# A change to a kernel

A Trainium2 kernel in raw Bass. Each change is traced through the code before it is run; then its result is given, and at the end why.

## The inputs

From the reference program:

~~~python
D_MODEL = 1024
BATCH = 1
SEQ = 256
DEPTH = 1
HEAD_DIM = 64
BRANCH_WIDTH = D_MODEL // 2
N_BRANCH = 3
CONV_WIDTH = BRANCH_WIDTH
CONV_K = 3
FOX_HEADS = BRANCH_WIDTH // HEAD_DIM
SWA_HEADS = BRANCH_WIDTH // HEAD_DIM
SWA_KV_HEADS = 2
SWA_GROUP = SWA_HEADS // SWA_KV_HEADS
WINDOW = 128
BLOCK = 128
N_BUCKETS = 32
MAX_DISTANCE = WINDOW
MEM_LEN = 256
X_HEADS = 4
X_HEAD_DIM = D_MODEL // X_HEADS
_FF_RAW = -(-8 * D_MODEL // 3)
D_FF = -(-_FF_RAW // 256) * 256
IN_COLS = (3 * CONV_WIDTH + 3 * FOX_HEADS * HEAD_DIM + FOX_HEADS
           + (SWA_HEADS + 2 * SWA_KV_HEADS) * HEAD_DIM + N_BRANCH * D_MODEL)
RMS_EPS = 1e-6
NEG_INF = -1e30
HG_HEADS = 8
HG_KEY_DIM = 128
HG_VAL_DIM = D_MODEL // HG_HEADS
HG_KEY = HG_HEADS * HG_KEY_DIM
HG_VAL = HG_HEADS * HG_VAL_DIM
HG_CHUNK = 64
SG_GROUPS = 8
SG_GROUP_DIM = 64
SG_WIDTH = SG_GROUPS * SG_GROUP_DIM
SG_CHUNK = 128
FFN_HIDDEN = ((8 * D_MODEL // 3 + 255) // 256) * 256
PLE_DIM = 256
EPS = 1e-6
def setup_inputs(seed=0):
    out = dict(first_inputs(seed))
    for name, value in second_inputs(seed + 1).items():
        if name != "x":
            out[name + "_2"] = value
    return out
def setup_inputs(seed=0):
    import zlib
    import numpy as np
    out = dict(_drawn_inputs(seed))
    spreads = {}
    factors = {'sink': 7.578,
     'xattn_norm_g': 4.187,
     'mem_norm_g': 2.726,
     'hg_norm_2': 2.713,
     'sg_ln_g_2': 2.677,
     'sg_ln_b_2': 5.68}
    for name, (base, spread) in spreads.items():
        noise = np.random.default_rng([zlib.crc32(name.encode()), seed]).standard_normal(out[name].shape)
        drawn = base * np.exp(spread * noise) if base else spread * noise
        out[name] = jnp.asarray(drawn.astype(out[name].dtype))
    for name, factor in factors.items():
        out[name] = (out[name] * factor).astype(out[name].dtype)
    return out
~~~

## The kernel

This version passes the check below. Parts that the changes do not touch are left out, as marked.

~~~python
import numpy as np
import concourse.bass as bass
from concourse import mybir
F32 = mybir.dt.float32
F32R = mybir.dt.float32r
U8 = mybir.dt.uint8
ALU = mybir.AluOpType
ACT = mybir.ActivationFunctionType
X_AXIS = mybir.AxisListType.X
P = 128
T = 256
EPS = 1e-6
# ... lines 13 to 28 left out
def constants():
    i = np.arange(P)
    ident = np.eye(P, dtype=np.float32)
# ... lines 32 to 54 left out
class Signal:
    def __init__(self, nc, name):
        self.sem, self.n, self.at = nc.alloc_semaphore(name), 0, {}
        self.counted = False
    def up(self, what):
        self.n += 1
        assert self.at.get(what, self.n) == self.n, what
        self.at[what] = self.n
        return self.sem, 1
    def on(self, what):
        return self.sem, self.at[what] if self.counted else 1
    def restart(self):
        self.n, self.counted = 0, True
class Count:
    def then_inc(self, *_):
        return self
# ... lines 71 to 75 left out
def build(nc, d, out):
    def at(name, shape, dt, kb):
        return nc.alloc_sbuf_tensor_at(name, shape, dt, offset=BASE + int(kb * KB))
# ... lines 79 to 86 left out
    HA = pair("ha", 8, 72)
    GC = at("gc", [P, P], F32, 88)
    ident = at("ident", [P, P], F32, 88.5)
# ... lines 90 to 95 left out
    zero = sc[:, 0:1]
    epsc = sc[:, 1:2]
    eps4 = sc[:, 2:3]
    X = at("xres", [P, 8, T], F32, 96)
# ... lines 100 to 121 left out
    bias = at("bias", [P, 8, 256], F32, 128)
# ... lines 123 to 168 left out
    ho = at("ho", [P, 4, T], F32, 140)
    hs = at("hs", [P, 4, T], F32, 144)
    hr = at("hr", [P, 4, T], F32, 148)
    ML = pair("ml", 8, 104)
    mtmp = [at(f"mtmp{i}", [P, 4, T], F32, 128 + 4 * i) for i in range(2)]
# ... lines 174 to 181 stand in the diff
    sinkc = sc[:, 8:16]
    fb = sc[0:16, 16:17]
    sel = sc[0:16, 40:64]
    lbc = sc[:, 100:116]
    lbm = sc[:, 116:132]
# ... lines 187 to 191 left out
    banks = [nc.alloc_psum_tensor(f"ps{i}", [P, 1024], F32) for i in range(4)]
    Sb = [banks[2][:, 0:512], banks[2][:, 512:1024]]
    Tb, Ob = banks[3][:, 0:512], banks[3][:, 512:1024]
    scratch = nc.dram_tensor("rel_rows", [8, 16, 384], F32)
    scr = scratch.ap()
# ... lines 197 to 202 stand in the diff
        return R[:, :].unsqueeze(1).broadcast_to([P, nm, T])
    def g_col(name, k):
        return GC[:, G_AT[name] + k:G_AT[name] + k + 1]
    s_id, s_m, s_x = sem("ld_ident"), [sem("ld_mem0"), sem("ld_mem1")], [sem("ld_x0"), sem("ld_x1")]
    s_g0, s_g, s_rb, s_m3, s_sink, s_fb, s_mk = (sem(f"ld_{n}") for n in (
        "gain0", "gain", "relb", "m3", "sink", "fbias", "masks"))
    s_small, s_scr, s_bias, s_x2 = (sem(f"ld_{n}") for n in ("small", "rows", "bias", "x_again"))
    s_ws, s_bsb, s_lng, s_lnb, s_p, s_out = (sem(f"ld_{n}") for n in ("ws", "bsb", "lng", "lnb", "p", "out"))
# ... lines 211 to 215 left out
    unit_done, half_done = signal("pe_unit"), signal("pe_half")
    pe_turn, pe_sum, pe_score, pe_val = (signal(f"pe_{n}") for n in ("turn", "sum", "score", "value"))
    hi_done, a_split, a_evac, a_stat, a_soft, a_mix = (signal(f"act_{n}") for n in (
        "hi", "split", "evac", "stat", "soft", "mix"))
    lo_done, v_split, v_evac, v_stat, v_soft, v_mix = (signal(f"dve_{n}") for n in (
        "lo", "split", "evac", "stat", "soft", "mix"))
    p_mix = signal("pool_mix")
    units, U, loaded, fills, ring = [], {}, [], [0] * RAW, []
# ... lines 224 to 236 left out
        for k0 in range(0, nk_total, step):
# ... lines 238 to 243 left out
        for k0 in range(0, nk_total, 4):
# ... lines 245 to 257 left out
    for k0 in (0, 4):
        parts = []
        for kk in range(4):
# ... lines 261 to 322 left out
    def whole(name):
        return unit_done.on(("unit", U[name][-1][0]))
    def half(name, j):
        return half_done.on((name, 0)) if j == 0 else whole(name)
# ... lines 327 to 331 left out
    def sync(e):
        def fetch(n):
# ... lines 334 to 338 left out
            for where, src in parts:
                e.dma_start(where(raw[n % RAW][:, 0:nk * ncol]), src).then_inc(s_raw[n % RAW], 16)
# ... lines 341 to 346 left out
        e.dma_start(ident[:, :], d["c_big"][:, 0:128]).then_inc(s_id, 16)
# ... lines 348 to 365 left out
        for i, (u, _, _) in enumerate(U["fq"]):
# ... lines 367 to 372 left out
        for g in range(8):
            e.dma_start(bias[16 * g:16 * g + 16, :, :],
# ... lines 375 to 408 left out
        for k in range(2):
            fetch_for_pair(e, fetch, "wa", k)
        e.wait_ge(*v_split.on(("ao", 1, 1)))
        e.dma_start(p_tm[:, :, :], d["p_2"].rearrange("a b (t p) n -> p (a b t) n", p=P)).then_inc(s_p, 16)
        fetch_for("wo0", "wo1", "ple0", "wo2", "wo3")
# ... lines 414 to 424 stand in the diff
            fetch(U[f"{name}{i}"][k][0] + 2 + RAW)
    def tensor(e):
        def weights(n):
            parts, nk, ncol = units[n]
            _, h, l = slots(n)
            view = "p (k n) -> p k n"
            return h.rearrange(view, k=nk), l.rearrange(view, k=nk)
        def arrived(n):
            e.wait_ge(*lo_done.on(n))
        def unit(name, i, H, s, ready=None, free=None, K=8, nm=4, width=P, off=0):
            n, k0, nk = U[name][i]
            wh, wl = weights(n)
            hi_x, lo_x = H[0], H[1]
            ps = banks[s]
            if free is not None:
                e.wait_ge(*free)
            arrived(n)
            tiles = [(m, kk) for kk in range(nk) for m in range(nm)]
# ... lines 443 to 445 left out
            for at_, (m, kk) in enumerate(tiles):
                k = k0 + kk
                if ready is not None and ready(k) != last_wait and m == 0:
                    last_wait = ready(k)
                    e.wait_ge(*last_wait)
                for j, (a, b) in enumerate(((wh, hi_x), (wh, lo_x), (wl, hi_x))):
                    mm = e.matmul(ps[0:width, m * T:(m + 1) * T], a[:, kk, m * width:(m + 1) * width], b[:, off + k, :],
                                  start=k == 0 and j == 0 and m % 2 == 0, stop=k == K - 1 and j == 2,
                                  skip_group_check=True)
                if at_ == len(tiles) - 1:
                    mm.then_inc(*unit_done.up(("unit", n)))
                elif k == K - 1 and m == 1:
                    mm.then_inc(*half_done.up((name, 0)))
        def piece(name, H, s, ready=None, free=None, K=8, last=False):
            last_wait = None
            for n, k0, nk in U[name]:
                wh, wl = weights(n)
                if free is not None and k0 == 0:
                    e.wait_ge(*free)
# ... lines 465 to 468 left out
                for m, kk in tiles:
                    k = k0 + kk
                    if ready is not None and ready(k) != last_wait and m == 0:
                        last_wait = ready(k)
                        e.wait_ge(*last_wait)
                    c, at_ = slice(m * P, (m + 1) * P), 512 * m
                    e.matmul(banks[s][:, at_:at_ + 512], wh[:, kk, c], H[2][:, :, k, :], start=k == 0, stop=False,
                             skip_group_check=True)
                    mm = e.matmul(banks[s][:, at_ + T:at_ + 512], wl[:, kk, c], H[0][:, k, :], start=False,
                                  stop=k == K - 1, skip_group_check=True)
                    if last and m == 0 and k == K - 1:
                        mm.then_inc(*half_done.up((name, 0)))
                mm.then_inc(*unit_done.up(("unit", n)))
        def linear(name, H, s, ready=None, free=None, between=None, K=8, **kw):
            for i in range(len(U[name])):
                unit(name, i, H, s, ready, free if i == 0 else None, K, **kw)
                if between is not None:
                    between(i)
        def both(names, H, ss, ready=None, frees=(None, None), between=None, K=8, **kw):
# ... lines 488 to 492 left out
        def unit_tm(name, i, H, s, free=None, ncol=512):
            n, k0, nk = U[name][i]
            wh, wl = weights(n)
            if free is not None:
                e.wait_ge(*free)
# ... lines 498 to 504 left out
            mm.then_inc(*unit_done.up(("unit", n)))
        def turn(name, src, s, g, free):
            if free is not None:
                e.wait_ge(*free)
            for k in range(4):
                for t_ in range(2):
                    mm = e.transpose(banks[s][:, k * T + t_ * P:k * T + t_ * P + P],
                                     src[:, t_, (4 * g + k) * P:(4 * g + k + 1) * P], ident[:, :])
                if k % 2:
                    mm.then_inc(*pe_turn.up((name, g, k // 2)))
        def rows_of(name, s, free):
            e.wait_ge(*free)
            for t_ in range(2):
                e.wait_ge(*v_stat.on(("diag", name, t_)))
                mm = e.matmul(banks[s][:, t_ * P:(t_ + 1) * P], ones[:, :], n_tm[:, 0, t_ * P:(t_ + 1) * P],
                              start=t_ == 0, stop=True, skip_group_check=True)
            mm.then_inc(*pe_sum.up(f"rows {name}"))
        def column_sums(name, buf, s, free, n, ready):
            e.wait_ge(*free)
            for k in range(n):
                if k % 2 == 0:
                    e.wait_ge(*ready(k // 2))
                mm = e.matmul(banks[s][:, 0:T], ones[:, :], buf[:, k, :], start=k == 0, stop=k == n - 1)
            mm.then_inc(*pe_sum.up(("sums", name)))
        def paired(names, H, ss, ready, frees):
            for i in range(2):
                e.wait_ge(*frees[i])
                arrived(U[names[i]][0][0])
            last_wait = None
            for k in range(8):
                if ready(k) != last_wait:
                    last_wait = ready(k)
                    e.wait_ge(*last_wait)
                for i in range(2):
                    n, _, _ = U[names[i]][0]
                    wh, wl = weights(n)
                    for m in range(2):
                        c, at_ = slice(m * P, (m + 1) * P), 512 * m
                        e.matmul(banks[ss[i]][:, at_:at_ + 512], wh[:, k, c], H[2][:, :, k, :], start=k == 0, stop=False,
                                 skip_group_check=True)
                        mm = e.matmul(banks[ss[i]][:, at_ + T:at_ + 512], wl[:, k, c], H[0][:, k, :], start=False,
                                      stop=k == 7, skip_group_check=True)
                    if k == 7:
                        mm.then_inc(*unit_done.up(("unit", n)))
        def sums_and_ple(name, s, free, i, ps, ready, ple_free):
            n, _, _ = U[f"ple{i}"][0]
# ... lines 551 to 561 stand in the diff
            e.wait_ge(*v_stat.on(("folded", name)))
            summed(0)
            summed(1)
            arrived(n)
            e.wait_ge(*ready)
            e.wait_ge(*ple_free)
            part(0)
            for k in (6, 7):
# ... lines 570 to 577 stand in the diff
                e.matmul(banks[3][:, 0:P], ones[:, :], ones[:, :], start=True, stop=True)
        e.wait_ge(*v_stat.on("constants"))
        keep_busy(8)
        e.wait_ge(s_g0, 32)
        e.wait_ge(s_id, 16)
        e.transpose(banks[3][:, 512:528], g_tm[0:16, :], ident[0:16, 0:16]).then_inc(*pe_turn.up("gains a"))
# ... lines 584 to 588 left out
        n, _, _ = U["fq"][0]
        wh, wl = weights(n)
        e.wait_ge(*a_split.on(("x", 0)))
        e.wait_ge(*hi_done.on(n))
        for j, (a, b) in enumerate(((wh, HA[0]), (wh, HA[1]), (wl, HA[0]))):
# ... lines 594 to 597 left out
            for k in range(2):
                for m in range(4):
                    mm = e.matmul(banks[0][:, m * T:(m + 1) * T], a[:, k, m * P:(m + 1) * P], b[:, k, :],
                                  start=k == 0 and j == 0 and m % 2 == 0, stop=False, skip_group_check=True)
        mm.then_inc(*unit_done.up(("unit", n)))
        e.wait_ge(s_x[1], 16)
        turn("x", x_tm, 2, 1, None)
        unit("fq", 1, HA, 0, x_ready)
# ... lines 606 to 608 left out
        unit("fq", 2, HA, 0, x_ready)
        rows_of("x", 3, v_stat.on("bt"))
        unit("fq", 3, HA, 0, x_ready)
        e.wait_ge(s_g, 16 * 11)
        e.wait_ge(*v_stat.on("gains a"))
        e.transpose(banks[3][:, 512:512 + G_N], g_tm[0:G_N, :], ident[0:G_N, 0:G_N]).then_inc(*pe_turn.up("gains b"))
        linear("fk", HA, 1, None, v_split.on(("x", 1)))
# ... lines 616 to 623 left out
        def scores(i):
# ... lines 625 to 633 left out
            if i == 0:
                e.wait_ge(*v_evac.on("fk"))
                e.wait_ge(*a_evac.on(("fv", 1)))
# ... lines 637 to 647 left out
            if w:
                mm = e.matmul(S[:, P:P + T], cA[b][:, P:T], cB[b][:, 0:T], start=False, stop=True,
                              skip_group_check=True)
            mm.then_inc(*pe_score.up(("attn", i)))
        def probs(i):
# ... lines 653 to 658 left out
            mm.then_inc(*pe_turn.up(("attn", i)))
        def values(i):
# ... lines 661 to 665 left out
            if i == 8:
                e.wait_ge(*a_evac.on(("sv", 1)))
            if i % 2 == 0 and i >= 2:
                e.wait_ge(*v_split.on(("y", i - 1)))
            e.matmul(Ob[row, 0:T], val[:, 0, c:c + 64], PT[i % 2][:, 0:T], start=True, stop=False,
                     skip_group_check=True)
            e.matmul(Ob[row, P:T], val[:, 1, c:c + 64], PT[i % 2][:, T:T + P], start=False, stop=True,
                     skip_group_check=True).then_inc(*pe_val.up(("attn", i)))
# ... lines 674 to 683 left out
        n, _, _ = U["skv"][0]
        wh, wl = weights(n)
        e.wait_ge(*v_evac.on("fg"))
        arrived(n)
        for k in range(8):
            for j, (a, b) in enumerate(((wh, HA[0]), (wh, HA[1]), (wl, HA[0]))):
                e.matmul(banks[0][:, 0:T], a[:, k, 0:P], b[:, k, :], start=k == 0 and j == 0, stop=k == 7 and j == 2,
                         skip_group_check=True)
        for t_ in range(2):
            for k in range(8):
                for j, (a, b) in enumerate(((wh, HA[0]), (wh, HA[1]), (wl, HA[0]))):
                    mm = e.matmul(banks[0][:, 512 + t_ * P:640 + t_ * P], b[:, k, t_ * P:(t_ + 1) * P],
                                  a[:, k, P:2 * P], start=k == 0 and j == 0, stop=k == 7 and j == 2,
                                  skip_group_check=True)
        mm.then_inc(*unit_done.up(("unit", n)))
        attention(1)
        linear("cc", HA, 1, None, v_evac.on("sq"), lambda i: attention(2 + i))
        e.wait_ge(*a_evac.on(("sv", 1)))
        linear("cu", HA, 0, None, v_evac.on("sk"), lambda i: attention(4 + i))
        linear("cb", HA, 1, None, v_evac.on("cc"), lambda i: attention(6 + i))
        for g in range(6):
            free = v_evac.on(("cu", "cb")[g]) if g < 2 else v_evac.on(f"gate{g - 2}")
# ... lines 706 to 787 left out
        def ffn(b, ss, ready, free_of, sums_bank, sums_free, name):
            for i in range(PIECES):
# ... lines 790 to 795 left out
                if b == "a" and i == 3:
# ... lines 797 to 800 left out
                    mm.then_inc(*pe_turn.up("ws"))
# ... lines 802 to 810 left out
        for i in range(4):
            free = (v_evac.on("ag9"), v_evac.on("au9"), v_stat.on(("ad", 0)), v_stat.on(("ad", 1)))[i]
# ... lines 813 to 833 left out
        def mix_values(i):
# ... lines 835 to 837 left out
            e.wait_ge(*a_evac.on((f"zi{i}", 1)))
            e.wait_ge(*(a_evac.on(("zv", 1)) if i == 0 else v_evac.on("bo")))
# ... lines 840 to 886 left out
        for m in range(4):
            for c in range(2):
                for u in range(2):
                    mm = e.matmul(banks[3][64 * u:64 * u + 64, m * T + c * P:m * T + c * P + P],
                                  zv[:, c, (2 * m + u) * 64:(2 * m + u) * 64 + 64], wsT[:, 2 * m + u, :], start=True,
                                  stop=True, skip_group_check=True)
        mm.then_inc(*pe_sum.up("spatial"))
        unit("fb1", 1, HA, 0)
        linear("zg1", HA, 1, None, a_mix.on(("sig", 1, 0)))
        linear("gb0", HA, 0, None, a_mix.on(("sig", 1, 1)), lambda i: mixer(1, 1 + i))
        linear("gb1", HA, 1, None, v_mix.on(("zg", 1)), lambda i: mixer(1, 3 + i))
        linear("wb0", BO, 0, lambda k: v_split.on("bo"), a_stat.on(("tanh", "gb0")), lambda i: mixer(1, 5), K=4)
        linear("wb1", BO, 1, None, a_stat.on(("tanh", "gb1")), lambda i: mixer(1, 6), K=4)
        linear("ga0", HA, 0, None, v_evac.on("wb0"), lambda i: mixer(1, 7 + i))
        linear("ga1", HA, 1, None, v_evac.on("wb1"), lambda i: mixer(1, 9 + i))
        def ao_ready(k):
            return v_split.on(("ao", k // 4, k % 4 // 2))
        unit("wa0", 0, AO, 0, ao_ready, a_stat.on(("tanh", "ga0")))
        mixer(1, 11)
        unit("wa1", 0, AO, 1, ao_ready, a_stat.on(("tanh", "ga1")))
        unit("wa0", 1, AO, 0, ao_ready)
        unit("wa1", 1, AO, 1, ao_ready)
# ... lines 909 to 912 left out
        for k in range(2):
            for t_ in range(2):
                mm = e.transpose(banks[0][:, k * T + t_ * P:k * T + t_ * P + P], p_tm[:, t_, k * P:(k + 1) * P],
                                 ident[:, :])
        mm.then_inc(*pe_turn.up("p"))
# ... lines 918 to 926 left out
        def x_ready_at(name):
            return lambda k: v_split.on((name, k if k < 2 else k // 2 + 1))
        ffn("b", (1, 3, 2, 0), x_ready_at("wo"), free_b, 0, a_evac.on(("pp", 0)), "ffn2")
        for i in range(4):
            free = (v_evac.on("bg9"), v_evac.on("bu9"), v_evac.on(("down", 0)), v_evac.on(("down", 1)))[i]
# ... lines 932 to 950 stand in the diff
        h = LEVEL[n]
        return a_mix.on(("am", i, n, w)) if h in (0, 64, 128) else v_mix.on(("am", i, n, w))
    def scalar(e):
        def hi(n):
            if n >= len(units):
                return
            r, h, _ = slots(n)
# ... lines 958 to 960 left out
            elif ring.index(n) >= SPLIT:
                e.wait_ge(*unit_done.on(("unit", ring[ring.index(n) - SPLIT])))
            e.activation(h, r, ACT.Copy).then_inc(*hi_done.up(n))
        def hi_for(*names):
            for name in names:
                for u, _, _ in U[name]:
                    hi(u + 2)
        def tables(name):
            e.preload_act_table_set(name)
        def scaled_hi(name, H_, g, src2, gain):
            for k in range(2):
                mm = e.activation(H_[0][:, 2 * g + k, :], src2(k), ACT.Copy, scale=gain(2 * g + k))
            mm.then_inc(*a_split.up((name, g)))
        def norm_hi(name, H_, gname, s, g, js=(0, 1)):
            for j in js:
                e.wait_ge(*pe_turn.on((name, g, j)))
                scaled_hi(name, H_, 2 * g + j, lambda k: banks[s][:, (2 * j + k) * T:(2 * j + k + 1) * T],
                          lambda c: g_col(gname, c))
        def rs_tm(name, src, col):
# ... lines 980 to 983 left out
            e.activation(sc[:, col:col + 2], sc[:, col:col + 2], ACT.Ln, bias=epsc,
                         scale=1.0 / 1024).then_inc(*a_stat.up(("ln", name)))
            e.wait_ge(*a_stat.on(("ln", name)))
            e.activation(sc[:, col:col + 2], sc[:, col:col + 2], ACT.Exp, bias=zero,
                         scale=-0.5).then_inc(*a_stat.up(("rs", name)))
        def evac_tm(name, s, dst, col=None):
            e.wait_ge(*whole(name))
            for t_ in range(2):
                e.activation(dst(t_), banks[s][:, t_ * 512:t_ * 512 + 512], ACT.Copy,
                             scale=1.0 if col is None else sc[:, col + t_:col + t_ + 1]).then_inc(*a_evac.up((name, t_)))
        def squares(name, src, buf, ready, scale_of=None):
            for g in range(4):
                e.wait_ge(*ready(g))
# ... lines 997 to 1002 left out
        def inverse_root(name, R, src, ready, scale=1.0 / 1024, bias=epsc):
            e.wait_ge(*ready)
            e.activation(R, src, ACT.Ln, bias=bias, scale=scale).then_inc(*a_stat.up(("ln", name)))
            e.wait_ge(*a_stat.on(("ln", name)))
            e.activation(R, R, ACT.Exp, bias=zero, scale=-0.5).then_inc(*a_stat.up(("r", name)))
# ... lines 1008 to 1027 left out
        e.wait_ge(*v_stat.on("lb zero"))
        e.activation(lbm, lbm, ACT.Exp, bias=zero).then_inc(*a_stat.up("lb"))
# ... lines 1030 to 1040 left out
        e.activation(cA[1][:, :], cA[1][:, :], ACT.Exp, bias=zero[0:16, :], scale=-1.0).then_inc(*a_stat.up("f exp"))
        e.wait_ge(*a_stat.on("f exp"))
        e.activation(cA[1][:, :], cA[1][:, :], ACT.Ln, bias=1.0).then_inc(*a_stat.up("f log"))
        def softmax(i):
# ... lines 1045 to 1047 left out
            if kind != "fox":
                e.activation(mx[:, 4:6], mx[:, 0:2], ACT.Exp, bias=sinkc[:, h:h + 1]).then_inc(*a_soft.up(("sink", i)))
# ... lines 1050 to 1052 left out
        def probs(i):
            e.wait_ge(*pe_turn.on(("attn", i)))
            if i >= 2:
                e.wait_ge(*pe_val.on(("attn", i - 2)))
            e.activation(PT[i % 2][:, :], Tb[:, 0:384], ACT.Copy).then_inc(*a_soft.up(("pt", i)))
        def y_hi(i):
# ... lines 1059 to 1063 left out
            e.activation(YH[:, y, :], Ob[:, 0:T], ACT.Copy).then_inc(*a_split.up(("y", i)))
# ... lines 1065 to 1072 left out
        e.wait_ge(*whole("skv"))
        for t_ in range(2):
            e.activation(sv[:, t_, :], banks[0][:, 512 + t_ * P:640 + t_ * P], ACT.Copy,
                         scale=sc[:, 22 + t_:23 + t_]).then_inc(*a_evac.up(("sv", t_)))
# ... lines 1077 to 1084 left out
        e.activation(YH[:, 0:4, :], cc[:, :, :], ACT.Copy).then_inc(*a_split.up("conv"))
        for i in range(6):
# ... lines 1087 to 1092 left out
            e.activation(gi, gi, ACT.Tanh, bias=zero, scale=0.5).then_inc(*a_stat.up(("gate", i)))
# ... lines 1094 to 1237 left out
        def mix_out(i):
            for j in range(2):
# ... lines 1240 to 1242 left out
                e.activation(hr[:, prs[j], :], hr[:, prs[j], :], ACT.Exp, bias=zero,
                             scale=-0.5).then_inc(*a_mix.up(("hr", i, j)))
# ... lines 1245 to 1248 left out
        def half_sigmoids(i, j):
            k_, g_ = ((kf, Pf), (kb, Pb))[j]
# ... lines 1251 to 1265 left out
        def half_logs(i, j):
            g_, l_, x_ = ((Pf, Qt[0], Xf), (Pb, Qt[1], Xb))[j]
# ... lines 1268 to 1306 left out
        for k, (u, _, _) in enumerate(U["zu"]):
            slot(u, 0, 2 + k)
        for t_ in range(2):
            e.activation(zv[:, t_, :], banks[3][:, t_ * 512:(t_ + 1) * 512], ACT.Gelu).then_inc(*a_evac.up(("zv", t_)))
        e.wait_ge(*whole("zu"))
        e.activation(zu[:, :, :], wide(banks[0][:, :]), ACT.Gelu).then_inc(*a_evac.up("zu"))
# ... lines 1313 to 1317 left out
        def tanh_zg(i):
            e.wait_ge(*whole(f"zg{i}"))
            if i:
                e.wait_ge(*v_mix.on(("q", 1)))
            e.activation(zt[:, :, :], wide(banks[1][:, :]), ACT.Tanh, bias=zero, scale=0.5).then_inc(
# ... lines 1323 to 1336 left out
        e.activation(var, var, ACT.Ln, bias=epsc).then_inc(*a_stat.up("zv ln"))
        e.wait_ge(*a_stat.on("zv ln"))
        e.activation(var, var, ACT.Exp, bias=zero, scale=-0.5).then_inc(*a_stat.up("zv r"))
# ... lines 1340 to 1353 left out
        e.activation(BO[0][:, :, :], bo[:, :, :], ACT.Copy).then_inc(*a_split.up("bo"))
        tanh_zg(1)
        def tanh_gate(name, gi, s):
            e.wait_ge(*whole(name))
            e.activation(gi, wide(banks[s][:, :]), ACT.Tanh, bias=zero, scale=0.5).then_inc(*a_stat.up(("tanh", name)))
# ... lines 1359 to 1365 left out
        for k, (u, _, _) in enumerate(U["ga0"]):
# ... lines 1367 to 1379 left out
        for i in range(2):
            for j in range(2):
                k0 = 4 * i + 2 * j
                e.wait_ge(*v_stat.on(("merged2", i, j)))
                e.activation(ML[0][:, k0:k0 + 2, :], mtmp[i][:, 2 * j:2 * j + 2, :], ACT.Copy,
                             scale=0.5).then_inc(*a_split.up(("ml", i, j)))
        def evac_pieces(name, square_name, piece, ss, before):
# ... lines 1387 to 1390 left out
            for g in range(3):
# ... lines 1392 to 1394 left out
                e.wait_ge(*whole(f"{piece}{g}"))
                e.activation(mix[:, 2 * g:2 * g + 2, :], split_sums(ss[g])[1], ACT.Copy).then_inc(*a_evac.up((name, g)))
            square(4)
            before(3)
            for m in range(2):
                e.wait_ge(*(half_done.on((f"{piece}3", 0)) if m == 0 else whole(f"{piece}3")))
                e.activation(mix[:, 6 + m, :], split_sums(ss[3])[1][:, m, :], ACT.Copy).then_inc(*a_evac.up((name, 3, m)))
            for m in range(2):
                square(6 + m, 1)
        def wo_before(g):
            if g == 0:
                hi_for("wo0", "wo1")
            elif g == 1:
                hi(U["ple0"][0][0] + 2)
                e.wait_ge(*pe_turn.on("p"))
                e.activation(PL[0][:, :, :], wide(banks[0][:, 0:512]), ACT.Copy).then_inc(*a_split.up("p"))
            else:
                hi_for(f"wo{g}")
        def bd_before(g):
            if g == 2:
                hi(U["ple1"][0][0] + 2)
            hi_for(f"bd{g}")
            if g == 0:
                tables("natural_log_exp_and_others")
        def add_normed(name, split_name, s, gain):
            inverse_root(name, Rm[:, :], banks[s][:, 0:T], pe_sum.on(("sums", name)))
            for g, (k, n) in enumerate(ROW_BLOCKS):
                e.wait_ge(*v_stat.on((split_name, g)))
                for k_ in range(k, k + n):
                    mm = e.activation(HA[0][:, k_, :], X[:, k_, :], ACT.Copy, scale=gain(k_))
# ... lines 1425 to 1431 stand in the diff
        ffn("b", "ffn2", lambda g: v_stat.on(("wo", g + 1)), 0, (1, 3, 2, 0))
        evac_pieces("down", "post ffn", "bd", (2, 0, 2, 0), bd_before)
# ... lines 1434 to 1455 stand in the diff
                hi(U[f"{name}{i}"][k][0] + 2)
    def vector(e):
        def lo(n):
            if n >= len(units):
                return
# ... lines 1461 to 1463 left out
        def lo_for(*names):
            for name in names:
                for u, _, _ in U[name]:
# ... lines 1467 to 1477 left out
        def split_lo(what, hi, lo_, src, scale=1.0):
            e.wait_ge(*a_split.on(what))
            if scale == 1.0:
                e.tensor_tensor(lo_, src, hi.bitcast(F32), ALU.subtract).then_inc(*v_split.up(what))
            else:
                e.scalar_tensor_tensor(out=lo_, in0=src, scalar=scale, in1=hi.bitcast(F32), op0=ALU.mult,
                                       op1=ALU.subtract).then_inc(*v_split.up(what))
        def diagonal(name, col):
            e.wait_ge(*a_stat.on(("rs", name)))
            for t_ in range(2):
                e.tensor_scalar(n_tm[:, 0, t_ * P:(t_ + 1) * P], ident[:, :], sc[:, col + t_:col + t_ + 1], None,
# ... lines 1489 to 1492 left out
        def evac(name, s, dst, R, scale=None, mark=True):
            e.wait_ge(*whole(name))
# ... lines 1495 to 1500 left out
        def fold(name, buf):
            e.wait_ge(*a_stat.on(("sq", name, 3)))
            e.tensor_tensor(buf[:, 0:4, :], buf[:, 0:4, :], buf[:, 4:8, :], ALU.add).then_inc(*v_stat.up(("fold4", name)))
            e.wait_ge(*v_stat.on(("fold4", name)))
            e.tensor_tensor(buf[:, 0:2, :], buf[:, 0:2, :], buf[:, 2:4, :], ALU.add).then_inc(*v_stat.up(("fold", name)))
# ... lines 1506 to 1509 left out
        e.wait_ge(*pe_turn.on("gains a"))
# ... lines 1511 to 1518 left out
        e.tensor_tensor(bt[:, :], banks[3][0:8, 0:384], small[0:8, 384:768], ALU.add).then_inc(*v_stat.up("bt"))
# ... lines 1520 to 1527 left out
        e.wait_ge(*pe_turn.on("gains b"))
# ... lines 1529 to 1531 left out
        e.tensor_tensor(lbm, gam, gam, ALU.subtract).then_inc(*v_stat.up("lb zero"))
# ... lines 1533 to 1542 left out
        e.tensor_scalar(omb, lbc, -1.0, 1.0, ALU.mult, ALU.add).then_inc(*v_stat.up("lb"))
# ... lines 1544 to 1549 left out
        e.wait_ge(*whole("fg"))
# ... lines 1551 to 1553 left out
        e.tensor_scalar(cA[0][:, :], cA[0][:, :], fb, None, ALU.add).then_inc(*v_stat.up("f logit"))
# ... lines 1555 to 1558 left out
        e.tensor_tensor_scan(cumc[:, :], cB[0][:, :], cA[1][:, :], 0.0, ALU.add, ALU.subtract).then_inc(
            *v_stat.up("cumulated"))
        def decays(i):
# ... lines 1562 to 1568 left out
            e.tensor_scalar(cB[b][:, :], cumc[:, :], sel[:, 1:2], sel[:, 16 + h:17 + h], ALU.mult,
                            ALU.add).then_inc(*v_soft.up(("c", i)))
        def softmax(i):
# ... lines 1572 to 1581 left out
            if i >= 3:
                e.wait_ge(*pe_turn.on(("attn", i - 3)))
# ... lines 1584 to 1594 left out
            if not w:
                e.tensor_tensor(mx[:, 2:4], mx[:, 2:4], mx[:, 4:6], ALU.add).then_inc(*v_soft.up(("sum", i)))
# ... lines 1597 to 1679 left out
        def add_half(name, linear, s, i, gain, bias_ready=None):
# ... lines 1681 to 1743 left out
        def ffn(b, name, ss):
            def prod_lo(i):
                split_lo((f"prod {b}", i), PR[0][:, 2 * i:2 * i + 2, :], PR[1][:, 2 * i:2 * i + 2, :], prod[i % 4][:, :, :])
            for i in range(PIECES):
                w = i % 4
                g_, p_ = silu[w][:, :, :], prod[w][:, :, :]
# ... lines 1750 to 1812 left out
        def half_gate(i, j):
            k_, g_, l_, x_ = ((kf, Pf, Qt[0], Xf), (kb, Pb, Qt[1], Xb))[j]
# ... lines 1815 to 1826 left out
        def half_log(i, j):
            g_, l_ = ((Pf, Qt[0]), (Pb, Qt[1]))[j]
# ... lines 1829 to 1841 left out
                e.tensor_tensor(Kt[0][:, :, :], kf[:, :, :], kb[:, :, :], ALU.add).then_inc(*v_mix.up(("k0", i)))
# ... lines 1843 to 1913 left out
        for t_ in range(2):
            e.wait_ge(*a_evac.on(("zv", t_)))
# ... lines 1916 to 1927 left out
        for t_ in range(2):
# ... lines 1929 to 1933 left out
            e.tensor_tensor(zv[:, t_, :], zv[:, t_, :], lnb[:, :], ALU.add).then_inc(*v_stat.up(("zv", t_)))
# ... lines 1935 to 1944 left out
        e.wait_ge(*a_evac.on("zu"))
# ... lines 1946 to 1958 left out
        for i in range(2):
            name, gi = f"wb{i}", gb[:, 4 * i:4 * i + 4, :]
            slot(U[name][0][0], 1, 5 + i)
            e.wait_ge(*whole(name))
# ... lines 1963 to 1965 left out
        for k, (u, _, _) in enumerate(U["ga0"]):
# ... lines 1967 to 1975 left out
        for i in range(2):
            e.wait_ge(*a_stat.on(("tanh", f"ga{i}")))
            e.wait_ge(*v_evac.on(f"wb{i}"))
            for j in range(2):
                r_, k0 = slice(2 * j, 2 * j + 2), 4 * i + 2 * j
                e.wait_ge(*half(f"wa{i}", j))
# ... lines 1982 to 1985 left out
                e.tensor_tensor(mtmp[i][:, r_, :], mtmp[i][:, r_, :], gb[:, k0:k0 + 2, :],
                                ALU.add).then_inc(*v_stat.up(("merged2", i, j)))
                split_lo(("ml", i, j), ML[0][:, k0:k0 + 2, :], ML[1][:, k0:k0 + 2, :], mtmp[i][:, r_, :], 0.5)
        def add_pieces(name, square_name, piece, ss, before):
            def fold_in(g):
# ... lines 1991 to 1993 left out
                e.tensor_tensor(nsq[:, 0:2, :], nsq[:, 0:2, :], nsq[:, 2 * g:2 * g + 2, :], ALU.add).then_inc(
                    *v_stat.up(("folded" if g == 2 else "fold", square_name)))
            for g in range(3):
# ... lines 1997 to 2000 left out
                e.wait_ge(*a_evac.on((name, g)))
                e.tensor_tensor(m_, split_sums(ss[g])[0], m_, ALU.add).then_inc(*v_evac.up((name, g)))
            fold_in(2)
            before(3)
            for m in range(2):
                m_ = mix[:, 6 + m, :]
                e.wait_ge(*a_evac.on((name, 3, m)))
                e.tensor_tensor(m_, split_sums(ss[3])[0][:, m, :], m_, ALU.add).then_inc(*v_evac.up((name, 3, m)))
# ... lines 2009 to 2024 left out
        def bd_before(g):
            if g == 2:
                lo(U["ple1"][0][0] + 2)
            lo_for(f"bd{g}")
        def add_normed(name, split_name, gname, gain):
# ... lines 2030 to 2039 left out
            for g, (k, n) in enumerate(ROW_BLOCKS):
                e.wait_ge(*v_stat.on(("nh", name, g)))
                x_ = X[:, k:k + n, :]
                e.tensor_tensor(x_, x_, nh[:, k:k + n, :], ALU.add).then_inc(*v_stat.up((split_name, g)))
# ... lines 2044 to 2047 left out
                for k_ in range(k, k + n):
                    mm = e.scalar_tensor_tensor(out=HA[1][:, k_, :], in0=X[:, k_, :], scalar=gain(k_),
                                                in1=HA[0][:, k_, :].bitcast(F32), op0=ALU.mult, op1=ALU.subtract)
                mm.then_inc(*v_split.up((split_name, g)))
        add_pieces("mix", "post mix", "wo", (2, 3, 1, 2), wo_before)
        add_normed("post mix", "wo", "norm_mix_post_2", lambda c: g_col("norm_ffn_pre_2", c))
        ffn("b", "ffn2", (1, 3, 2, 0))
        add_pieces("down", "post ffn", "bd", (2, 0, 2, 0), bd_before)
# ... lines 2056 to 2070 stand in the diff
                lo(U[f"{name}{i}"][k][0] + 2)
    def gpsimd(e):
        def mixer(i, n):
            h = LEVEL[n]
            Xfl, Xbu = halves(Xf[:, :, :], h)[0], halves(Xb[:, :, :], h)[1]
            Pfu, Pbl = halves(Pf[:, :, :], h)[1], halves(Pb[:, :, :], h)[0]
            shp = [P, 4 * T // (2 * h), h]
            if n == 1:
                e.wait_ge(*a_mix.on(("log k", i, 1)))
                e.wait_ge(*v_mix.on(("in ready", i)))
# ... lines 2081 to 2084 left out
            e.tensor_tensor(Xfl, Xfl, Pfu[:, :, h - 1:h].broadcast_to(shp), ALU.add).then_inc(*p_mix.up(("xf", i, n)))
            if n > 1:
                e.wait_ge(*a_mix.on(("kup", i, n)))
            e.tensor_tensor(Xbu, Xbu, Pbl[:, :, 0:1].broadcast_to(shp), ALU.add).then_inc(*p_mix.up(("xb", i, n)))
# ... lines 2089 to 2091 left out
    for engine in (sync, tensor, scalar, vector, gpsimd):
# ... lines 2093 to 2095 left out
    with nc.Block() as block:
        @block.sync
        def _(e):
            sync(e)
        @block.tensor
        def _(e):
            tensor(e)
        @block.scalar
        def _(e):
            scalar(e)
        @block.vector
        def _(e):
            vector(e)
        @block.gpsimd
        def _(e):
# ... lines 2111 to 2132 left out
~~~

## The check

Each version is built for the chip and then run in the instruction-level simulator with its race detector on. The run must end, and the outputs must be finite and agree with the reference within bounds. A version can fail by a data race, a semaphore race, a deadlock, NaN or inf, wrong values, a read of memory that it has not written, or a refusal by the build. The simulator fills memory that was never written with NaN and refuses most reads of bytes that still belong to an earlier tile.

## Change 1, to the kernel above

~~~diff
--- before.py
+++ after.py
@@ -174,8 +174,8 @@
     mix = at("mix", [P, 8, T], F32, 182)
     p_tm = at("p_tm", [P, 2, 256], F32, 120)
     PL = (at("pl_hi", [P, 2, T], F32R, 192), at("pl_lo", [P, 2, T], F32R, 194))
-    tg = [at(f"tg{i}", [P, 4, T], F32, 148 + 4 * i) for i in range(2)]
-    pp = at("pp", [P, 8, T], F32, 196)
+    tg = [at(f"tg{i}", [P, 2, 512], F32, 148 + 4 * i) for i in range(2)]
+    pp = at("pp", [P, 2, 1024], F32, 196)
     ple_hi, ple_lo = at("ple_hi", [P, 1024], F32R, 148), at("ple_lo", [P, 1024], F32R, 152)
     y_tm = at("y_tm", [P, 2, 1024], F32, 104)
     relb = sc[0:32, 32:40]
@@ -197,6 +197,11 @@
     def split_sums(s):
         two = banks[s][:, :].rearrange("p (m u t) -> p m u t", u=2, t=T)
         return two[:, :, 0, :], two[:, :, 1, :]
+    def by_rows(s):
+        return banks[s][:, :].rearrange("p (t n) -> p t n", t=2)
+    ENDS = [(0, 0, 512), (1, 0, 256), (1, 256, 512)]
+    def end_at(end):
+        return (banks[0][:, 0:512], banks[0][:, 512:768], banks[2][:, 0:256])[end]
     def wide(ap):
         return ap.rearrange("p (m t) -> p m t", t=T)
     def rows4(R, nm=4):
@@ -414,11 +419,11 @@
         ffn("b")
         fetch_for("pg0", "pg1")
         ov = out.rearrange("a (t p) n -> p (a t) n", p=P)
-        for i in range(2):
-            for j in range(2):
-                k0 = 4 * i + 2 * j
-                e.wait_ge(*a_evac.on(("y", i, j)))
-                e.dma_start(ov[:, :, k0 * P:k0 * P + T], y_tm[:, :, k0 * P:k0 * P + T]).then_inc(s_out, 16)
+        e.wait_ge(*v_stat.on(("out", 0)))
+        e.dma_start(ov[:, :, 0:512], y_tm[:, :, 0:512]).then_inc(s_out, 16)
+        for end, (t_, a, b) in enumerate(ENDS):
+            e.wait_ge(*v_stat.on(("out", 1, end)))
+            e.dma_start(ov[:, t_, 512 + a:512 + b], y_tm[:, t_, 512 + a:512 + b]).then_inc(s_out, 16)
         e.wait_ge(s_out, 64)
     def fetch_for_pair(e, fetch, name, k):
         for i in range(2):
@@ -551,11 +556,12 @@
             wh, wl = weights(n)
             def summed(k):
                 return e.matmul(banks[s][:, 0:T], ones[:, :], nsq[:, k, :], start=k == 0, stop=k == 7)
-            def part(m):
+            def part(q):
+                t_, c = q // 2, slice(T * (q % 2), T * (q % 2) + T)
                 for k in range(2):
                     for j, (a, b) in enumerate(((wh, PL[0]), (wh, PL[1]), (wl, PL[0]))):
-                        mm = e.matmul(banks[ps][:, m * T:(m + 1) * T], a[:, k, m * P:(m + 1) * P], b[:, k, :],
-                                      start=k == 0 and j == 0 and m % 2 == 0, stop=k == 1 and j == 2,
+                        mm = e.matmul(banks[ps][:, q * T:(q + 1) * T], b[:, k, t_ * P:(t_ + 1) * P], a[:, k, c],
+                                      start=k == 0 and j == 0 and q % 2 == 0, stop=k == 1 and j == 2,
                                       skip_group_check=True)
                 return mm
             e.wait_ge(*free)
@@ -570,8 +576,8 @@
                 e.wait_ge(*a_stat.on(("sq", name, k)))
                 mm = summed(k)
             mm.then_inc(*pe_sum.up(("sums", name)))
-            for m in (1, 2, 3):
-                mm = part(m)
+            for q in (1, 2, 3):
+                mm = part(q)
             mm.then_inc(*unit_done.up(("unit", n)))
         def keep_busy(n):
             for _ in range(n):
@@ -932,19 +938,45 @@
             piece(f"bd{i}", PR, (2, 0)[i % 2], (lambda k: v_split.on(("prod b", k // 2))) if i == 0 else None, free, K=22,
                   last=i == 3)
         sums_and_ple("post ffn", 1, v_evac.on("bg10"), 1, 3, v_split.on("p"), v_evac.on("bu10"))
-        linear("pg0", HA, 2, x_ready_at("bd"), v_evac.on(("down", 2)))
-        linear("pg1", HA, 0, None, v_evac.on(("down", 3, 1)))
+        def gate_unit(name, i, places, ready=None, free=None, row_last=False):
+            n, k0, _ = U[name][i]
+            wh, wl = weights(n)
+            if free is not None:
+                e.wait_ge(*free)
+            arrived(n)
+            def product(where, t_, a, b, kk):
+                k = k0 + kk
+                for j, (w, x) in enumerate(((wh, HA[0]), (wl, HA[0]), (wh, HA[1]))):
+                    mm = e.matmul(where, x[:, k, t_ * P:(t_ + 1) * P], w[:, kk, a:b], start=k == 0 and j == 0,
+                                  stop=k == 7 and j == 2, skip_group_check=True)
+                return mm
+            if not row_last:
+                for kk in range(4):
+                    if ready is not None:
+                        e.wait_ge(*ready(k0 + kk))
+                    for where, t_, a, b in places:
+                        mm = product(where, t_, a, b, kk)
+            else:
+                for end, (where, t_, a, b) in enumerate(places):
+                    for kk in range(4):
+                        mm = product(where, t_, a, b, kk)
+                    if end < 2:
+                        mm.then_inc(*half_done.up((name, end)))
+            mm.then_inc(*unit_done.up(("unit", n)))
+        pg0_at = [(banks[2][:, 512 * t_:512 * t_ + 512], t_, 0, 512) for t_ in range(2)]
+        pg1_at = [(end_at(end), *ENDS[end]) for end in range(3)]
+        gate_unit("pg0", 0, pg0_at, x_ready_at("bd"), v_evac.on(("down", 2)))
+        gate_unit("pg0", 1, pg0_at, x_ready_at("bd"))
         for i in range(2):
-            s = (1, 3)[i]
             e.wait_ge(*(a_stat.on(("ln", "post ffn")) if i == 0 else a_evac.on(("pp", 1))))
-            for j in range(2):
-                k0 = 4 * i + 2 * j
-                e.wait_ge(*v_stat.on(("out", i, j)))
-                for t_ in range(2):
-                    for k in range(2):
-                        mm = e.transpose(banks[s][:, 512 * j + t_ * T + k * P:512 * j + t_ * T + (k + 1) * P],
-                                         X[:, k0 + k, t_ * P:(t_ + 1) * P], ident[:, :])
-                mm.then_inc(*pe_turn.up(("out", i, j)))
+            for t_ in range(2):
+                for k in range(4):
+                    mm = e.transpose(banks[(1, 3)[i]][:, 512 * t_ + k * P:512 * t_ + (k + 1) * P],
+                                     X[:, 4 * i + k, t_ * P:(t_ + 1) * P], ident[:, :])
+            mm.then_inc(*pe_turn.up(("out", i)))
+        e.wait_ge(*a_stat.on(("tg", 0)))
+        gate_unit("pg1", 0, pg1_at, None, v_evac.on(("down", 3, 1)))
+        gate_unit("pg1", 1, pg1_at, row_last=True)
     def x_out(h):
         return Sb[h // 2] if h % 2 else Ob
     def mix_taken(i, n, w):
@@ -1425,7 +1457,7 @@
                 mm.then_inc(*a_split.up((split_name, g)))
         def ple(i, s):
             e.wait_ge(*whole(f"ple{i}"))
-            e.activation(pp[:, 4 * i:4 * i + 4, :], banks[s][:, :], ACT.Copy, scale=0.5).then_inc(*a_evac.up(("pp", i)))
+            e.activation(pp[:, :, 512 * i:512 * i + 512], by_rows(s), ACT.Copy, scale=0.5).then_inc(*a_evac.up(("pp", i)))
         evac_pieces("mix", "post mix", "wo", (2, 3, 1, 2), wo_before)
         add_normed("post mix", "wo", 3, lambda c: g_col("norm_ffn_pre_2", c))
         ple(0, 0)
@@ -1434,22 +1466,12 @@
         add_normed("post ffn", "bd", 1, lambda c: 1.0)
         ple(1, 3)
         hi_for("pg0")
-        def gate_out(i, s):
-            for j in range(2):
-                e.wait_ge(*half(f"pg{i}", j))
-                e.activation(tg[i][:, 2 * j:2 * j + 2, :], banks[s][:, 512 * j:512 * j + 512], ACT.Tanh, bias=zero,
-                             scale=0.5).then_inc(*a_stat.up(("tg", i, j)))
-        def turn_out(i, s):
-            for j in range(2):
-                k0 = 4 * i + 2 * j
-                e.wait_ge(*pe_turn.on(("out", i, j)))
-                e.activation(y_tm[:, :, k0 * P:k0 * P + T],
-                             banks[s][:, 512 * j:512 * j + 512].rearrange("p (t n) -> p t n", t=2),
-                             ACT.Copy).then_inc(*a_evac.up(("y", i, j)))
-        gate_out(0, 2)
-        turn_out(0, 1)
-        gate_out(1, 0)
-        turn_out(1, 3)
+        tables("exp_and_others")
+        e.wait_ge(*whole("pg0"))
+        e.activation(tg[0][:, :, :], by_rows(2), ACT.Tanh, bias=zero, scale=0.5).then_inc(*a_stat.up(("tg", 0)))
+        for end, (t_, a, b) in enumerate(ENDS):
+            e.wait_ge(*(half_done.on(("pg1", end)) if end < 2 else whole("pg1")))
+            e.activation(tg[1][:, t_, a:b], end_at(end), ACT.Tanh, bias=zero, scale=0.5).then_inc(*a_stat.up(("tg", 1, end)))
     def hi_for_pair(hi, name):
         for k in range(2):
             for i in range(2):
@@ -2056,15 +2078,21 @@
         add_normed("post ffn", "bd", "norm_ffn_post_2", lambda c: 1.0)
         lo_for("pg0")
         for i in range(2):
-            for j in range(2):
-                k0 = 4 * i + 2 * j
-                g_ = tg[i][:, 2 * j:2 * j + 2, :]
-                e.wait_ge(*a_stat.on(("tg", i, j)))
-                e.wait_ge(*a_evac.on(("pp", i)))
-                e.scalar_tensor_tensor(out=g_, in0=g_, scalar=1.0, in1=pp[:, k0:k0 + 2, :], op0=ALU.add,
-                                       op1=ALU.mult).then_inc(*v_stat.up(("gated", i, j)))
-                e.wait_ge(*v_stat.on(("gated", i, j)))
-                e.tensor_tensor(X[:, k0:k0 + 2, :], X[:, k0:k0 + 2, :], g_, ALU.add).then_inc(*v_stat.up(("out", i, j)))
+            c = slice(512 * i, 512 * i + 512)
+            e.wait_ge(*pe_turn.on(("out", i)))
+            e.wait_ge(*a_evac.on(("pp", i)))
+            e.tensor_tensor(y_tm[:, :, c], by_rows((1, 3)[i]), pp[:, :, c], ALU.add).then_inc(*v_stat.up(("turned", i)))
+        def gate_out(g_, y_, p_, what):
+            e.tensor_tensor(g_, g_, p_, ALU.mult).then_inc(*v_stat.up(("gated", what)))
+            e.wait_ge(*v_stat.on(("gated", what)))
+            e.tensor_tensor(y_, y_, g_, ALU.add).then_inc(*v_stat.up(what))
+        e.wait_ge(*a_stat.on(("tg", 0)))
+        gate_out(tg[0][:, :, :], y_tm[:, :, 0:512], pp[:, :, 0:512], ("out", 0))
+        for end, (t_, a, b) in enumerate(ENDS):
+            c = slice(512 + a, 512 + b)
+            e.wait_ge(*v_stat.on(("turned", 1)))
+            e.wait_ge(*a_stat.on(("tg", 1, end)))
+            gate_out(tg[1][:, t_, a:b], y_tm[:, t_, c], pp[:, t_, c], ("out", 1, end))
     def lo_for_pair(lo, name):
         for k in range(2):
             for i in range(2):
~~~

### Trace

1. Hunks in order.
   - Buffers: `tg` becomes `[P,2,512]`, `pp` becomes `[P,2,1024]`, at the same offsets (148, 152, 196).
   - Helpers: `by_rows`, `ENDS` and `end_at` (banks[0] 0:512, banks[0] 512:768, banks[2] 0:256).
   - sync: four output DMAs on `s_out`, waiting on `v_stat` ("out",0) and ("out",1,end).
   - tensor: `part(q)` swaps its operands. `gate_unit` replaces `linear` for pg0 and pg1. The transposes of X no longer wait for ("out",i,j), and a wait on ("tg",0) is added.
   - scalar: `ple` writes `pp[:, :, 512*i:...]`, `tables("exp_and_others")` is added, one Tanh serves pg0 and three serve pg1; `turn_out` goes.
   - vector: a PSUM-reading add into `y_tm`, then multiply and add.

2. Sizes. `tg` is 2·512·4 = 4 KiB, equal to 4·256·4. `pp` is 2·1024·4 = 8 KiB, equal to 8·256·4. The footprint is unchanged, so no space sum is needed.

3. Does the new `pp` order touch bytes earlier? The old `ple(0)` filled 196..200. The new one fills `pp[:, 0, 0:512]` at 196..198 and `pp[:, 1, 0:512]` at 200..202. The 200..202 part is therefore written before ffn b rather than after it. A tenant there during ffn b would be hurt. The allocations on lines 100 to 168 are mostly left out; the printed ones near it (`PL` 192..196, `mix` 182..190) do not reach 200. No printed line shows a conflict.

4. `part(q)`. For q=0: t_=0, c=0:256, columns 0:256. For q=1: columns 256:512. For q=2: t_=1, c=0:256, columns 512:768. For q=3: c=256:512, columns 768:1024. The stationary operand is `b[:, k, t_*P:...]` with 128 columns, and the moving one is weights with 256 columns, so the result is tokens by features, as `by_rows` reads it. `start` is set at q=0 and q=2, the first writes in their 2 KiB banks. q=1 finds clear bits and overwrites, which is the rule the Trainium skill's PSUM page gives for groups in disjoint columns of one bank. The interleaved `summed` calls go to another bank: s=1 against ps=3 in the printed call. Closed.

5. `gate_unit` assumes two units of four k each. Does `U["pg0"]` have that? The filling lines are left out. `hi_for("pg0")` splits units u+2 only and is the last such call, so it covers pg1 when pg0 and pg1 have two units each; with four each, pg1's tail would never be split. With K=8, two units mean nk=4. This agrees.

6. pg0 by hand. Unit 0, kk=0, k=0: waits `arrived(n)` and `v_split` ("bd",0), then three products for t_=0 into banks[2][:,0:512] and three for t_=1 into 512:1024, with `start` only at j=0. Unit 1 ends at k=7, j=2 with `stop`. `x_ready_at` gives g=0,1,2,2,3,3,4,4, so the last wait is ("bd",4). `wl` is covered by `lo_done`, and HA[1] by `v_split`. HA as stationary operand with 128 columns is what `skv` also issues; a 512-column moving operand fills one bank exactly. Bank free: `v_evac` ("down",2), whose piece 2 used bank 2.

7. Transposes of X. Removing ("out",i,j) raises the question whether X is final and stays unchanged. The last writer is `e.tensor_tensor(x_, x_, nh..., ALU.add)` in `add_normed`. Its v_stat count precedes the later `v_split` bd increment on the same vector queue, and the scalar HA[0] write waits for that v_stat. PE has waited for ("bd",4). The new vector code no longer writes X, so the old write-after-read pair also disappears.
   For i=0 the target is banks[1], whose sums were last read by the Ln waited for through ("ln","post ffn"). For i=1 it is banks[3], released by `a_evac` ("pp",1). Each tile t_, k lands at 512·t_+128·k, up to 1024. One increment follows each i.

8. pg1 and bank reuse. End 2 lies in banks[2][:,0:256], where pg0's result was. `e.wait_ge(*a_stat.on(("tg", 0)))` precedes, and that Tanh is bank 2's only reader. banks[0] waits for ("down",3,1). The three places are three different banks, each with its own `start`.
   In unit 1, end 0 finishes first and raises half_done ("pg1",0). The scalar then reads banks[0] 0:512 while PE writes banks[0] 512:768. These are columns of a 4 KiB tensor on either side of the 2 KiB boundary, so they are different banks. End 1 is read while PE writes banks[2]. End 2 is read after `whole("pg1")`. No collision follows; the PSUM page says only the same bank and quadrant collides.

9. Could a count be met by another increment? Each Signal has a single engine's queue behind it. half_done receives ends 0 and 1 in PE order, and matmuls complete in program order by the TensorE page. unit_done increments once per unit, as before.

10. Vector RAW on `y_tm`. ("turned",0) writes columns 0:512 of both rows and `gate_out` adds to them without an explicit wait on that name. Does a same-engine stale read follow? v_stat runs turned0, turned1, gated("out",0); the wait on the gated count needs all three increments, so turned0 has completed. The ends wait explicitly on ("turned",1). The multiply on `tg` waits for its Tanh. Every tensor_tensor has at most one PSUM input: `by_rows` with `pp` in SBUF.

11. `y_tm` spans 104..112 over ML hi. ML is read by wo on PE before pg0 on the same queue, and the vector write waits for `pe_turn` ("out",0). `tg` at 148..156 lies over `ple_hi`/`ple_lo`; Tanh for pg0 comes after ple1's matmuls through `whole("pg0")`, and those of pg1 later still.

12. Values. The old result was X + (1+tanh)·pp; the new one is (Xᵀ+pp)+tanh·pp. `pp` keeps scale 0.5 and Tanh keeps 0.5. The feature columns are 512·i in both gate and transpose. Tanh and Copy are in the `exp_and_others` set by the ScalarE page, and no Ln follows the switch.

13. Output and progress. The DMAs cover columns 0:512, row block 0 512:1024, row block 1 512:768 and 768:1024. 4·16 = 64 equals the final wait. The chain ple(1) → transposes → tg0 → pg1 → three Tanh → vector → sync has no cycle: tg0 needs only pg0, and scalar issues ple(1) before it.

14. Forecast: a pass is expected. The riskiest new access is pg1's third place in bank 2, closed by the wait on ("tg",0); the earlier write of 200..202 remains a point resting on unprinted allocations.

Verdict before the run: it passes the check (chance of passing: 82 in 100).

### Result

The version passed the check. It also gave the right result on a Trainium2 chip.

## Why change 1 passed

A near version failed with a data race:

~~~text
PsumBankConflict: PSUM bank conflict (core 0): Activation READ(ps0) and the earlier PE WRITE(ps0) both use PSUM bank 1, partitions 0-31, and nothing orders them: the earlier instruction is PE instruction #6997 and engine Activation is only synchronized with PE instructions through #6985.
Prior Instruction I-8201 :  PE Matmult out=[dt.float32@ps0_set+768:[[1024, 128], [1, 256]]] in=[dt.float32r@whi1_53_set+1792:[[2048, 128], [1, 256]], dt.float32r@ha_58_set+3968:[[4096, 128], [1, 128]]] start_tensor_calc=False stop_tensor_calc=True tile_size=(128, 128) tile_position=(0, 0)  update:S[pe_unit]++1
[cut]
~~~

From that version to this one (the hunks that bear on the fault; one other is left out):

~~~diff
--- before.py
+++ after.py
@@ -201,4 +201,6 @@
         return banks[s][:, :].rearrange("p (t n) -> p t n", t=2)
     ENDS = [(0, 0, 512), (1, 0, 256), (1, 256, 512)]
+    def end_at(end):
+        return (banks[0][:, 0:512], banks[0][:, 512:768], banks[2][:, 0:256])[end]
     def wide(ap):
         return ap.rearrange("p (m t) -> p m t", t=T)
@@ -943,25 +945,27 @@
                 e.wait_ge(*free)
             arrived(n)
-            def product(t_, kk, a, b):
+            def product(where, t_, a, b, kk):
                 k = k0 + kk
                 for j, (w, x) in enumerate(((wh, HA[0]), (wl, HA[0]), (wh, HA[1]))):
-                    mm = e.matmul(banks[s][:, 512 * t_ + a:512 * t_ + b], x[:, k, t_ * P:(t_ + 1) * P], w[:, kk, a:b],
-                                  start=k == 0 and j == 0, stop=k == 7 and j == 2, skip_group_check=True)
+                    mm = e.matmul(where, x[:, k, t_ * P:(t_ + 1) * P], w[:, kk, a:b], start=k == 0 and j == 0,
+                                  stop=k == 7 and j == 2, skip_group_check=True)
                 return mm
-            if not ends:
+            if not row_last:
                 for kk in range(4):
                     if ready is not None:
                         e.wait_ge(*ready(k0 + kk))
-                    for t_ in range(2):
-                        mm = product(t_, kk, 0, 512)
+                    for where, t_, a, b in places:
+                        mm = product(where, t_, a, b, kk)
             else:
-                for end, (t_, a, b) in enumerate(ENDS):
+                for end, (where, t_, a, b) in enumerate(places):
                     for kk in range(4):
-                        mm = product(t_, kk, a, b)
+                        mm = product(where, t_, a, b, kk)
                     if end < 2:
                         mm.then_inc(*half_done.up((name, end)))
             mm.then_inc(*unit_done.up(("unit", n)))
-        gate_unit("pg0", 0, 2, x_ready_at("bd"), v_evac.on(("down", 2)))
-        gate_unit("pg0", 1, 2, x_ready_at("bd"))
+        pg0_at = [(banks[2][:, 512 * t_:512 * t_ + 512], t_, 0, 512) for t_ in range(2)]
+        pg1_at = [(end_at(end), *ENDS[end]) for end in range(3)]
+        gate_unit("pg0", 0, pg0_at, x_ready_at("bd"), v_evac.on(("down", 2)))
+        gate_unit("pg0", 1, pg0_at, x_ready_at("bd"))
         for i in range(2):
             e.wait_ge(*(a_stat.on(("ln", "post ffn")) if i == 0 else a_evac.on(("pp", 1))))
@@ -971,6 +975,7 @@
                                      X[:, 4 * i + k, t_ * P:(t_ + 1) * P], ident[:, :])
             mm.then_inc(*pe_turn.up(("out", i)))
-        gate_unit("pg1", 0, 0, None, v_evac.on(("down", 3, 1)))
-        gate_unit("pg1", 1, 0, ends=True)
+        e.wait_ge(*a_stat.on(("tg", 0)))
+        gate_unit("pg1", 0, pg1_at, None, v_evac.on(("down", 3, 1)))
+        gate_unit("pg1", 1, pg1_at, row_last=True)
     def x_out(h):
         return Sb[h // 2] if h % 2 else Ob
@@ -1467,6 +1472,5 @@
         for end, (t_, a, b) in enumerate(ENDS):
             e.wait_ge(*(half_done.on(("pg1", end)) if end < 2 else whole("pg1")))
-            e.activation(tg[1][:, t_, a:b], banks[0][:, 512 * t_ + a:512 * t_ + b], ACT.Tanh, bias=zero,
-                         scale=0.5).then_inc(*a_stat.up(("tg", 1, end)))
+            e.activation(tg[1][:, t_, a:b], end_at(end), ACT.Tanh, bias=zero, scale=0.5).then_inc(*a_stat.up(("tg", 1, end)))
     def hi_for_pair(hi, name):
         for k in range(2):
~~~

The place most easily broken is pg1's last unit, where scalar reads one end while PE still writes the next. In the near version end 2 went to `banks[s][:, 512 * t_ + a:512 * t_ + b]` with s=0, columns 768:1024, beside end 1 at 512:768: both in PSUM bank 1. Scalar waits for `half_done.on(("pg1", end))` of end 1 and reads it; end 2 adds 4·3 = 12 matmuls after that signal. The message fits: Activation is synchronized through #6985, the conflicting write is #6997, twelve later, at `ps0_set+768` with 256 columns. The printed part does not show the activation's operand, but end 0's Tanh reads bank 0 and end 2's waits for the whole unit, so the reader is end 1's Tanh.

The rule, from the message and the Trainium skill's PSUM page, is that two engines may not use one bank and quadrant unordered, whatever the columns. `end_at` now puts end 2 in `banks[2][:, 0:256]`, so the three ends have three banks, and end 2 is read after `whole("pg1")`.

That place still held pg0's sums, so PE first does `e.wait_ge(*a_stat.on(("tg", 0)))`, after the Tanh over `by_rows(2)`. That Tanh itself waits only for pg0, which PE issues before this wait, and the run ended without a deadlock.

The trace in hindsight. The forecast was right, and step 8 decided it with the right cause: three ends in three banks, and the ("tg",0) wait before bank 2 is reused.

One phrase in step 8 is too wide: "that Tanh is bank 2's only reader". It is the only printed reader of pg0's result; down pieces 0 and 2, by `ss` (2, 0, 2, 0), are read there too, and pg0's wait on ("down",2) covers them.

Step 3 (bytes 200..202 written before ffn b), step 5 (two units each) and step 11 (wo reading ML) rested on left-out lines; the pass shows no fault from any of them in the simulator, and the chip result was right.

To carry over. When a matmul's result is handed to another engine in parts, check that the part being read and the part still being written lie in different 2 KiB PSUM banks, and that a borrowed bank's previous reader is waited for.
